# A change to a kernel

A Trainium2 kernel in raw Bass. Each change is traced through the code before it is run; then its result is given, and at the end why.

## The inputs

From the reference program:

~~~python
D_MODEL = 2048
BATCH = 1
SEQ = 256
DEPTH = 1
CTX_LEN = 256
GRID_W = 64
N_MIXERS = 3
MIXER_NA = 0
MIXER_GMLP = 1
MIXER_CONV = 2
NA_HEADS = 16
HEAD_DIM = D_MODEL // NA_HEADS
WIN_H = 8
WIN_W = 16
QROWS = 2
GM_WIDTH = 2 * D_MODEL
GM_GROUPS = 16
GM_GROUP_DIM = GM_WIDTH // GM_GROUPS
GM_CHUNK = 128
FFN_DIM = 5504
N_MOD = 6
EPS = 1e-6
H_A = 8
DQK_A = 128
DV_A = 256
D_A = H_A * DV_A
QK_A = H_A * DQK_A
CHUNK = 64
CONV_K = 4
H_B = 16
D_NOPE = 128
D_ROPE = 64
D_HQK = D_NOPE + D_ROPE
D_VB = 128
D_B = H_B * D_VB
Q_LORA = 512
KV_LORA = 512
Q_BLOCK = 128
ROPE_THETA = 10000.0
NEG_INF = -1e30
SPLIT_SIZES = (QK_A, QK_A, D_A, D_A, H_A, H_A, D_A, Q_LORA, KV_LORA, D_ROPE, D_B, D_MODEL, D_MODEL)
N_IN = sum(SPLIT_SIZES)
_drawn_inputs = setup_inputs
def setup_inputs(seed=0):
    out = dict(first_inputs(seed))
    for name, value in second_inputs(seed + 1).items():
        if name != "x":
            out[name + "_2"] = value
    return out
def setup_inputs(seed=0):
    import zlib
    import numpy as np
    out = dict(_drawn_inputs(seed))
    spreads = {}
    factors = {'norm_mix_g': 8.0,
     'b_ada': 2.739,
     'na_q_g': 8.0,
     'na_k_g': 8.0,
     'na_rpb': 8.0,
     'ffn_conv_b': 8.0,
     'norm_g_2': 8.0,
     'mlstm_norm_g_2': 8.0,
     'q_lat_g_2': 8.0,
     'kv_lat_g_2': 8.0,
     'q_norm_g_2': 8.0,
     'k_norm_g_2': 8.0}
    for name, (base, spread) in spreads.items():
        noise = np.random.default_rng([zlib.crc32(name.encode()), seed]).standard_normal(out[name].shape)
        drawn = base * np.exp(spread * noise) if base else spread * noise
        out[name] = __import__('jax').numpy.asarray(drawn.astype(out[name].dtype))
    for name, factor in factors.items():
        out[name] = (out[name] * factor).astype(out[name].dtype)
    return out
~~~

## The kernel

This version passes the check below. Parts that the changes do not touch are left out, as marked.

~~~python
import numpy as np
import concourse.bass as bass
import concourse.mybir as mybir
F32 = mybir.dt.float32
F32R = mybir.dt.float32r
I32 = mybir.dt.int32
ALU = mybir.AluOpType
ACT = mybir.ActivationFunctionType
AX = mybir.AxisListType.X
T = 256
D = 2048
KC = 16
KB = 1024
NEG = -1.0e30
EPS = 1e-6
ADA_W = 1024
NRAW = 5
NSPL = 3
AHEAD = 2
ADA_PE = (0, 1, 3, 4, 6, 8, 9, 11, 12, 14)
ADA_DVE = (2, 5, 7, 10, 13, 15)
TWO_PI = 2 * np.pi
class Queue:
    def __init__(self, sem):
        self.sem, self.n, self.items, self.seen = sem, 0, [], {}
    def wait(self, toks):
        for t in toks:
            if t is None:
                continue
            if isinstance(t, list):
                self.wait(t)
                continue
            sem, val = t
            if self.seen.get(id(sem), 0) < val:
                self.seen[id(sem)] = val
                self.items.append(lambda e, sem=sem, val=val: e.wait_ge(sem, val))
    def do(self, fn, *toks):
        self.wait(toks)
        self.n += 1
        self.items.append(lambda e: fn(e).then_inc(self.sem, 1))
        return (self.sem, self.n)
    def quiet(self, fn, *toks):
        self.wait(toks)
        self.items.append(fn)
    def dma(self, fn, sem, *toks):
        self.wait(toks)
        self.items.append(lambda e: fn(e).then_inc(sem, 16))
class Side:
    def __init__(self, gen):
        self.gen, self.done = gen, False
    def step(self):
        if not self.done:
            try:
                next(self.gen)
            except StopIteration:
                self.done = True
def tile_plan():
    plan = []
    def ada(col):
        return [("ada", "w_ada", k, 1, [(col, ADA_W)]) for k in range(KC)]
    def mat(w, segs, k0=0, nk=KC):
        width = sum(s[1] for s in segs)
        step = max(1, 1024 // width)
        return [("mat", w, k, min(step, k0 + nk - k), segs) for k in range(k0, k0 + nk, step)]
    def weave(a, b):
        out, n = [], 0
        for i, t in enumerate(a):
            out.append(t)
            while n < len(b) and n * len(a) < (i + 1) * len(b):
                out.append(b[n])
                n += 1
        return out
# ... lines 73 to 89 left out
    for g0, g1, k0, nk in ((0, 11, 0, 22), (11, 22, 22, 21)):
# ... lines 91 to 119 left out
def mla_group(mat, g):
    heads = range(4 * g, 4 * g + 4)
    return (mat("w_uq", [(192 * h + 128, 64) for h in heads], 0, 4)
            + mat("w_uq", [(192 * h, 128) for h in heads], 0, 4)
            + mat("w_ukv", [(256 * h, 128) for h in heads], 0, 4)
            + mat("w_ukv", [(256 * h + 128, 128) for h in heads], 0, 4))
def build(nc, I, out):
    plan = tile_plan()
    base = 16512
    def at(name, shape, dt, kb):
        return nc.alloc_sbuf_tensor_at(name, shape, dt, offset=base + int(kb * KB))
    PE, AC, DV, PO, SP = (Queue(nc.alloc_semaphore(n)) for n in ("s_pe", "s_act", "s_dve", "s_pool", "s_sp"))
    s_const = nc.alloc_semaphore("s_const")
    s_raw = [nc.alloc_semaphore(f"s_raw{i}") for i in range(NRAW)]
    s_pad = nc.alloc_semaphore("s_pad")
    s_bh = [nc.alloc_semaphore(f"s_bh{i}") for i in range(2)]
    s_out = nc.alloc_semaphore("s_out")
# ... lines 137 to 139 left out
    X = at("X", [128, KC, T], F32, 44)
# ... lines 141 to 143 left out
    def const(name, shape, dt=F32):
        n = int(np.prod(shape[1:])) * 4
        t = at(name, shape, dt, used[0])
        used[0] += ((n + 31) // 32 * 32) / KB
        assert used[0] <= 74, (name, used[0])
        return t
    ident = const("ident", [128, 128])
    ones = const("ones", [128, 128])
    means = const("means", [128, 7])
    m2048, m512, m256, m192, m128 = (means[:, n:n + 1] for n in range(5))
    na_mask = const("na_mask", [128, 64])
# ... lines 155 to 158 left out
    MOD = const("MOD", [128, 6, KC])
    MODC = const("MODC", [128, 2, KC])
    bada = const("bada", [128, 6, KC])
    CS = const("CS", [128, 2, KC])
# ... lines 163 to 172 left out
    DIAG = at("DIAG", [128, 4, 128], F32, 74)
# ... lines 174 to 177 left out
    RQ = const("RQ", [128, 2, 8])
    dcol = const("dcol", [128, 6])
    CV = const("CV", [128, 3, 4, 8])
    XHL = at("XHL", [128, 2, KC, 512], F32R, 76)
    XC = at("XC", [128, KC, T], F32, 140)
    OHL = at("OHL", [128, 2, KC, T], F32R, 140)
    QB = [at(f"QB{i}", [128, 2, T], F32, 172 + 10 * i) for i in range(2)]
    KBf = [at(f"KB{i}", [128, 2, 512], F32, 174 + 10 * i) for i in range(2)]
    VB = [at(f"VB{i}", [128, 4, T], F32, 178 + 10 * i) for i in range(2)]
    SB = [at(f"SB{i}", [128, 512], F32, 192 + 2 * i) for i in range(2)]
    BH = [at(f"BH{i}", [128, 6, 64], F32, 196 + 1.5 * i) for i in range(2)]
    PT = at("PT", [128, 4, T], F32, 199)
    SQ = [at(f"SQ{i}", [128, 512], F32, 203 + 2 * i) for i in range(2)]
    RX = at("RX", [128, 512], F32, 190)
    NT = [at(f"NT{i}", [128, 4, T], F32, 172 + 4 * i) for i in range(2)]
    MT = [at(f"MT{i}", [128, T], F32, 180 + i) for i in range(6)]
    padt = at("padt", [120, 2, 128], F32, 192)
    rpbt = at("rpbt", [120, 2, 31], F32, 194)
    FHL = at("FHL", [128, 2, KC, T], F32R, 76)
    HID = at("HID", [128, 2, 22, T], F32R, 108)
    fcw = at("fcw", [128, 86, 3], F32, 152)
    fcb = at("fcb", [128, 86], F32, 153.25)
    CA = [at(f"CA{i}", [128, 2, 512], F32, 154 + 4 * i) for i in range(2)]
    CE = [at(f"CE{i}", [128, 512], F32, 162 + 2 * i) for i in range(2)]
    HHL = at("HHL", [128, 2, KC, T], F32R, 76)
    LAT = at("LAT", [128, 2, 2, 4, T], F32R, 108)
    HA = at("HA", [128, KC, T], F32, 124)
    OB = at("OB", [128, KC, T], F32, 140)
    MQK = [at(f"MQK{i}", [128, 4, T], F32, 156 + 8 * i) for i in range(2)]
    MV = [at(f"MV{i}", [128, 2, 512], F32, 160 + 8 * i) for i in range(2)]
    LQN = [at(f"LQN{i}", [128, 4, T], F32, 156 + 16 * i) for i in range(2)]
    LKN = [at(f"LKN{i}", [128, 4, T], F32, 160 + 16 * i) for i in range(2)]
    LV = [at(f"LV{i}", [128, 2, 512], F32, 164 + 16 * i) for i in range(2)]
    LQR = [at(f"LQR{i}", [128, 2, T], F32, 168 + 16 * i) for i in range(2)]
    LKR = [at(f"LKR{i}", [128, 2, T], F32, 170 + 16 * i) for i in range(2)]
    LTMP = at("LTMP", [128, 4, T], F32, 172)
    MA = at("MA", [128, 2, 128], F32, 185)
    ME = at("ME", [128, 384], F32, 186)
    MP = at("MP", [128, 384], F32, 188)
    MSQ = at("MSQ", [128, 512], F32, 191)
    MN = at("MN", [128, 2, T], F32, 197)
    LS = at("LS", [128, 3, 128], F32, 188)
    LP = at("LP", [128, 3, 128], F32, 189.5)
    SQN = at("SQN", [128, 4, T], F32, 191)
    SQR = at("SQR", [128, 2, T], F32, 195)
    RT = at("RT", [128, 2, T], F32, 197)
    KRT = at("KRT", [128, 2, T], F32, 201)
    CSN = at("CSN", [128, 2, T], F32, 203)
    RG = [at(f"RG{i}", [128, 4, T], F32, 60 + 4 * i) for i in range(2)]
    VHL = at("VHL", [128, 2, KC, T], F32R, 156)
    WHL = at("WHL", [128, 2, KC, T], F32R, 76)
    GA = at("GA", [128, KC, T], F32, 108)
    GB = at("GB", [128, KC, T], F32, 124)
    PG = [nc.alloc_psum_tensor(f"PG{i}", [128, 2, 512], F32) for i in range(2)]
    PS = [nc.alloc_psum_tensor(f"PS{i}", [128, 512], F32) for i in range(4)]
    held = [False] * 4
    class Banks(dict):
        def __setitem__(self, i, t):
            dict.__setitem__(self, i, t)
            held[i] = False
    psf = Banks({i: None for i in range(4)})
    pad_dram = nc.dram_tensor("pad_rpb", [16 * 15 * 128 + 256], F32)
    nconst = [0]
    def load(dst, src, *toks):
        SP.dma(lambda e: e.dma_start(dst, src), s_const, *toks)
        nconst[0] += 16
    def loaded():
        return (s_const, nconst[0])
# ... lines 246 to 253 left out
    t_const = loaded()
# ... lines 255 to 268 left out
        kind, w, k, nk, segs = plan[i]
# ... lines 270 to 282 left out
    def front_one():
# ... lines 284 to 286 left out
        kind, w, k, nk, segs = plan[i]
        s = i % NRAW
        n = nk * sum(x[1] for x in segs)
        src = raw[s][:, 0:n]
# ... lines 291 to 298 left out
        else:
# ... lines 300 to 316 left out
            else:
                first = k == (ADA_DVE[0] if both else 0)
                for acc, c in [(ada_acc[a], 0)] + ([(ada_ctx[a], 1)] if both else []):
                    if first:
                        t = DV.do(lambda e, acc=acc, c=c: e.tensor_scalar(acc[:, :], src, CSs[:, c, k:k + 1], None,
# ... lines 322 to 330 left out
            if k == KC - 1:
                fin = ada_finish(a, col, both, [ada_last[(a, c)] for c in range(1 + both)] + ([row_tok[a]] if both else []))
                state["ada"] += 1
                job = Side(fin)
                ada_jobs[a] = job
                jobs_side.insert(0, job)
                b = state["ada"] % 2
                if ada_jobs[b] is not None:
                    drain(ada_jobs[b])
        state["front"] += 1
        while issue_dma():
            pass
    ada_last = {}
    row_tok = [None, None]
    ada_row = [at(f"ada_row{i}", [2, ADA_W], F32, 164 + 4 * i) for i in range(2)]
    ada_jobs = [None, None]
    ada_ctx = [at(f"ada_ctx{i}", [128, ADA_W], F32, 156 + 4 * i) for i in range(2)]
    def ada_finish(a, col, both, toks):
        j0, c0 = col // D, (col % D) // 128
        nc_ = 1 + both
        for b in range(8):
            for c, acc in enumerate((ada_acc[a], ada_ctx[a])[:nc_]):
                PE.quiet(lambda e, b=b, acc=acc, c=c: e.matmul(
                    PS[3][:, nc_ * b + c:nc_ * b + c + 1], acc[:, 128 * b:128 * b + 128], ones[:, 0:1],
                    start=b == 0 and c == 0, stop=False, skip_group_check=True), toks, psf[3], t_const)
            if both:
                PE.quiet(lambda e, b=b: e.matmul(PS[3][:, 2 * b:2 * b + 2], ada_row[a][:, 128 * b:128 * b + 128],
                                                 ident[0:2, 0:2], start=False, stop=False, skip_group_check=True))
        tp = PE.do(lambda e: e.matmul(PS[3][:, 16:17], ones[:, :], ones[:, 0:1], start=False, stop=True,
                                      skip_group_check=True))
        for c, dst in enumerate((MOD, MODC)[:nc_]):
            td = DV.do(lambda e, dst=dst, c=c: e.tensor_tensor(dst[:, j0, c0:c0 + 8], PS[3][:, c:nc_ * 8:nc_],
                                                               bada[:, j0, c0:c0 + 8], ALU.add), tp)
            mod_tok[(c, col)] = td
        psf[3] = td
        reduce_free[a] = tp
        yield
    def step_sides(k=1):
        for q, n in ((jobs_evac, 1), (jobs_side, k)):
            for _ in range(n):
                while q and q[0].done:
                    q.pop(0)
                if q:
                    q[0].step()
    def until(cond):
        n = 0
        while not cond():
            step_sides()
            n += 1
            assert n < 10000
    def drain(job):
        until(lambda: job.done)
    def drain_all():
        until(lambda: all(j.done for j in jobs_evac + jobs_side))
    def side(gen):
        j = Side(gen)
        jobs_side.append(j)
        return j
    def next_mat():
        b = state["back"]
        while state["front"] < len(plan) and state["mats"] <= b + AHEAD - 1 or state["mats"] <= b:
            front_one()
        while state["front"] < len(plan) and plan[state["front"]][0] == "ada":
            front_one()
        kind, w, k, nk, segs = plan[mat_pos[b]]
        m = b % NSPL
        width = sum(x[1] for x in segs)
        hi = wh[m][:, 0:nk * width].rearrange("p (c n) -> p c n", c=nk)
        lo = wl[m][:, 0:nk * width].rearrange("p (c n) -> p c n", c=nk)
        state["back"] += 1
        return m, hi, lo, k, nk, width, spl_tok[b]
    gset = [0]
    gfree = [None, None]
    gbusy = [False, False]
    def gemm(nk_total, k0, act, t_act, outs, evac, tok_mode=False, sides=1):
        g = gset[0] % 2
        gset[0] += 1
        until(lambda: not gbusy[g])
        ps = PG[g]
        started = set()
        done = 0
        while done < nk_total:
            m, hi, lo, k, nk, width, tok = next_mat()
            for c in range(nk):
                final = done + c == nk_total - 1
                ta = t_act(k + c - k0) if callable(t_act) else t_act
                todo = []
                for bank, dst, sel_ in outs(ps):
                    ah, al = act(k + c - k0)
                    for wx, ax in ((hi, ah), (hi, al), (lo, ah)):
                        st = bank not in started
                        started.add(bank)
                        if tok_mode:
                            l_, r_ = ax[:, sel_[0]:sel_[1]], wx[:, c, :]
                        else:
                            l_, r_ = wx[:, c, sel_[0]:sel_[1]], ax
                        todo.append(lambda e, dst=dst, l_=l_, r_=r_, st=st, sp=final and wx is lo: e.matmul(
                            dst, l_, r_, start=st, stop=sp, skip_group_check=True))
                for n, fn in enumerate(todo):
                    if n == len(todo) - 1 and c == nk - 1:
                        last = PE.do(fn)
                        spl_free[m] = last
                    else:
                        PE.quiet(fn, tok, ta, gfree[g])
                if not (final and c == nk - 1):
                    step_sides(sides)
            done += nk
        gbusy[g] = True
        def rel(t):
            gfree[g] = t
            gbusy[g] = False
        job = Side(evac(ps, last, rel))
        jobs_evac.append(job)
        step_sides(sides)
        return job
    def blocks(n, tlen=T):
        per = 512 // tlen
        def outs(ps):
            return [(j // per, ps[:, j // per, (j % per) * tlen:(j % per) * tlen + tlen], (128 * j, 128 * j + 128))
                    for j in range(n)]
        return outs
    ps_next = [0]
    nbanks = [3]
    def take():
        while True:
            for _ in range(nbanks[0]):
                i = ps_next[0] % nbanks[0]
                ps_next[0] += 1
                if not held[i]:
                    held[i] = True
                    return i
            yield
    def col_sums(dst, items, first, *toks):
        toks = list(toks)
        for a, (lhs, rhs) in enumerate(items):
            PE.quiet(lambda e, lhs=lhs, rhs=rhs, a=a: e.matmul(dst, lhs, rhs, start=first and a == 0, stop=False,
                                                               skip_group_check=True), toks, t_const)
    cv_free = [None, None, None]
    cv_n = [0]
    def rsqrt_cols(src, n, eps, *toks):
        s = cv_n[0] % 3
        cv_n[0] += 1
        v, y, a = CV[:, s, 0, 0:n], CV[:, s, 1, 0:n], CV[:, s, 2, 0:n]
        t = DV.do(lambda e: e.tensor_scalar(v, src, eps, 1.0e38, ALU.add, ALU.min), *toks, cv_free[s])
        t = DV.do(lambda e: e.tensor_scalar(y.bitcast(I32), v.bitcast(I32), -0.5, 1597463007.0, ALU.mult, ALU.add), t)
        for _ in range(3):
            t = DV.do(lambda e: e.scalar_tensor_tensor(out=a, in0=y, scalar=-0.5, in1=y, op0=ALU.mult, op1=ALU.mult), t)
            t = DV.do(lambda e: e.tensor_tensor(a, a, v, ALU.mult), t)
            t = DV.do(lambda e: e.scalar_tensor_tensor(out=y, in0=a, scalar=1.5, in1=y, op0=ALU.add, op1=ALU.mult), t)
        return y, t, s
    diag_free = [None]
    def spread(cols, n, t):
        d = DIAG[:, 0:n, :]
        td = DV.do(lambda e: e.tensor_tensor(d, ident[:, :].unsqueeze(1).to_broadcast([128, n, 128]),
                                             cols.unsqueeze(2).to_broadcast([128, n, 128]), ALU.mult),
                   t, diag_free[0], t_const)
        yield
        i = yield from take()
        tp = PE.do(lambda e: e.matmul(PS[i][:, 0:128 * n], ones[:, :], d.rearrange("p a n -> p (a n)"), start=True,
                                      stop=True), td, psf[i])
        diag_free[0] = tp
        return i, tp, td
    def split(hi, lo, src, toks, shift=None):
        if shift is None:
            ta = AC.do(lambda e: e.activation(hi, src, ACT.Copy), *toks)
            return DV.do(lambda e: e.tensor_tensor(lo, src, hi, ALU.subtract), ta, *toks)
        ta = AC.do(lambda e: e.activation(hi, src, ACT.Identity, bias=shift), *toks)
        return DV.do(lambda e: e.scalar_tensor_tensor(out=lo, in0=src, scalar=shift, in1=hi, op0=ALU.add,
                                                      op1=ALU.subtract), ta, *toks)
    CSs = const("CSs", [128, 2, KC])
    t_cs = AC.do(lambda e: e.activation(CSs[:, :, :], CS[:, :, :], ACT.Silu), t_const)
    t_gq = DV.do(lambda e: e.tensor_scalar(gqk[:, 0:1], gqk[:, 0:1], 128.0 ** -0.5, None, ALU.mult), t_const)
    t_gn = DV.do(lambda e: e.tensor_scalar(gn[:, 0:1], gn[:, 0:1], 192.0 ** -0.5, None, ALU.mult))
    t_gr = DV.do(lambda e: e.tensor_scalar(gr[:, 0:1], gr[:, 0:1], 192.0 ** -0.5, None, ALU.mult))
    tz = PO.do(lambda e: e.memset(padt[:, :, :], 0.0))
    tz = PO.do(lambda e: e.tensor_copy(padt[:, :, 48:79], rpbt[:, :, :]), tz, t_const)
    SP.dma(lambda e: e.dma_start(pad_dram[0:30720].rearrange("(a p n) -> p a n", a=2, n=128), padt[:, :, :]), s_pad, tz)
    SP.dma(lambda e: e.dma_start(X[:, :, :], I["xT"].rearrange("(c p) t -> p c t", p=128)), s_const)
    SP.dma(lambda e: e.dma_start(XC[:, :, :], I["ctxT"].rearrange("(c p) t -> p c t", p=128)), s_const)
    nconst[0] += 32
    t_x = loaded()
    t_pad = (s_pad, 16)
    nt_free = [None, None]
    nt_n = [0]
    def square4(src, tok):
        b = nt_n[0] % 2
        nt_n[0] += 1
        return b, AC.do(lambda e: e.activation(NT[b][:, :, :], src, ACT.Square), tok, nt_free[b])
    def add_squares(i, b, tok, first):
        for c in range(4):
            for t in range(2):
                f = lambda e, b=b, c=c, t=t: e.matmul(PS[i][:, t:t + 1], NT[b][:, c, 128 * t:128 * t + 128], m2048,
                                                      start=first and c == 0 and t == 0, stop=False,
                                                      skip_group_check=True)
                if c == 3 and t == 1:
                    nt_free[b] = PE.do(f)
                else:
                    PE.quiet(f, tok, psf[i], t_const)
        return nt_free[b]
    def finish_norm(i, tp, dst):
        y, t, s = rsqrt_cols(PS[i][:, 0:2], 2, EPS, tp)
        psf[i] = t
        yield
        i, tp, cv_free[s] = yield from spread(y, 2, t)
        t = AC.do(lambda e: e.activation(dst, PS[i][:, 0:T], ACT.Copy), tp)
        psf[i] = t
        return t
    rx_tok = [None, None]
    def first_norm(z, src):
        i = yield from take()
        for g in range(4):
            b, t = square4(src[:, 4 * g:4 * g + 4, :], t_x)
            yield
            tp = add_squares(i, b, t, g == 0)
            yield
        rx_tok[z] = yield from finish_norm(i, tp, RX[:, T * z:T * z + T])
    n0, n1 = side(first_norm(0, X)), side(first_norm(1, XC))
    for _ in range(64):
# ... lines 549 to 558 left out
    def modulated(src, gain, shift, r, hi, lo, out_tok, toks):
        for c in range(KC):
            b = c % 6
            t = DV.do(lambda e, c=c, b=b: e.scalar_tensor_tensor(out=MT[b][:, :], in0=src(c), scalar=gain(c), in1=r,
                                                                 op0=ALU.mult, op1=ALU.mult), toks, mt_free[b])
            out_tok.append(split(hi(c), lo(c), MT[b][:, :], [t], shift(c) if shift else None))
            mt_free[b] = out_tok[-1]
            yield
    def ahead(job, toks):
        def get(k):
            while len(toks) < min(KC, k + 4):
                job.step()
            return toks[k]
        return get
# ... lines 573 to 577 left out
    t_hq = ahead(jx, hx)
    gx, gc_ = ahead(jx, hx), ahead(jc, hc_)
    def t_hk(k):
        return [gx(k), gc_(k)]
    vt = {}
    QF, KF, VF = [None, None], [None, None], [None, None]
    sqf = [None]
    bh_free = [None, None]
    bh_cnt = [0, 0]
# ... lines 587 to 592 left out
    def rev(tile, off, dims):
        return bass.AP(tile, off + 63, dims + [[-1, 64]])
    def q_evac(g, b):
        def evac(ps, tp, rel):
            ta = AC.do(lambda e: e.activation(rev(SQ[0], 0, [[512, 128], [64, 8]]),
                                              ps[:, 0, :].rearrange("p (a n) -> p a n", n=64), ACT.Square),
                       tp, sq_free[0])
            tb = AC.do(lambda e: e.activation(rev(QB[b], 0, [[512, 128], [64, 8]]),
                                              ps[:, 0, :].rearrange("p (a n) -> p a n", n=64), ACT.Copy,
                                              scale=gqk[:, 0:1]), kv_free[b], t_gq, t_h)
            rel(tb)
            yield
            i = yield from take()
            for n in range(4):
                col_sums(PS[i][:, n:n + 1], [(SQ[0][:, 128 * n:128 * n + 128], m128)], n == 0, ta, psf[i])
            sq_free[0] = tp = PE.do(PE.items.pop())
            yield
            y, t, s = rsqrt_cols(PS[i][:, 0:4], 4, EPS, tp)
            psf[i] = t
            t = DV.do(lambda e: e.tensor_copy(RQ[:, b, 0:4], y), t, kv_free[b])
            cv_free[s] = t
            vt[("q", g)] = [t, tb]
        return evac
    def k_evac(g, b):
        def evac(ps, tp, rel):
            ts = []
            for j in range(2):
                ta = AC.do(lambda e, j=j: e.activation(SQ[j][:, :], ps[:, j, :], ACT.Square), tp, sq_free[j])
                tb = AC.do(lambda e, j=j: e.activation(KBf[b][:, j, :], ps[:, j, :], ACT.Copy, scale=gqk[:, 1:2]),
                           kv_free[b], t_h)
                ts.append((ta, tb))
            rel(tb)
            yield
            toks = []
            for j in range(2):
                i = yield from take()
                for n in range(4):
                    col_sums(PS[i][:, n:n + 1], [(SQ[j][:, 128 * n:128 * n + 128], m128)], n == 0, ts[j][0], psf[i])
                sq_free[j] = tp = PE.do(PE.items.pop())
                yield
                y, t, s = rsqrt_cols(PS[i][:, 0:4], 4, EPS, tp)
                psf[i] = t
                i, tp, cv_free[s] = yield from spread(y, 4, t)
                yield
                t = DV.do(lambda e, i=i, j=j: e.tensor_tensor(KBf[b][:, j, :], PS[i][:, :], KBf[b][:, j, :], ALU.mult),
                          tp, ts[j][1])
                psf[i] = t
                toks.append(t)
            vt[("k", g)] = toks
        return evac
    def attention(g, b):
        while ("v", g) not in vt or ("k", g) not in vt:
            yield
        for hh in range(2):
            h = 2 * g + hh
            s = h % 2
            for half in range(2):
                src = bass.AP(pad_dram, (h * 15 + 5 - half) * 128, [[1, 64], [128, 6], [1, 64]])
                SP.dma(lambda e, src=src, s=s, half=half: e.dma_start(BH[s][64 * half:64 * half + 64, :, :], src),
                       s_bh[s], t_pad, bh_free[s])
                bh_cnt[s] += 16
            tb = PO.do(lambda e, s=s: e.tensor_tensor(BH[s][:, :, :], BH[s][:, :, :],
                                                      na_mask[:, :].unsqueeze(1).to_broadcast([128, 6, 64]), ALU.add),
                       (s_bh[s], bh_cnt[s]), t_const)
            yield
            banks, tp, t1_, t2_, tm, tx = [], [], [], [], [], []
            for t in range(2):
                i = yield from take()
                banks.append(i)
                tp.append(PE.do(lambda e, t=t, i=i, hh=hh: e.matmul(
                    PS[i][:, :], QB[b][:, hh, 128 * t:128 * t + 128], KBf[b][:, hh, :], start=True, stop=True),
                    vt[("q", g)], vt[("k", g)], psf[i]))
            yield
            for t, i in enumerate(banks):
                t1_.append(DV.do(lambda e, t=t, i=i, s=s, hh=hh: e.scalar_tensor_tensor(
                    out=SB[t][:, 0:256], in0=PS[i][:, 0:256], scalar=RQ[:, b, 2 * hh + t:2 * hh + t + 1],
                    in1=BH[s][:, 2 - 2 * t:6 - 2 * t, :].rearrange("p a n -> p (a n)"), op0=ALU.mult, op1=ALU.add),
                    tp[t], tb, sb_free[t], t_pad, vt[("q", g)]))
            bh_free[s] = t1_[1]
            yield
            for t, i in enumerate(banks):
# ... lines 674 to 680 left out
                                                               negate=True), t2_[t], t1_[t]))
            yield
            for t in range(2):
                tx.append(AC.do(lambda e, t=t: e.activation(SB[t][:, :], SB[t][:, :], ACT.Exp,
                                                            bias=s1[:, 2 * t:2 * t + 1],
                                                            accum_out=s1[:, 2 * t + 1:2 * t + 2]), tm[t]))
            yield
            te = []
            for t in range(2):
                tr = DV.do(lambda e, t=t: e.reciprocal(s1[:, 4 + t:5 + t], s1[:, 2 * t + 1:2 * t + 2]), tx[t])
                te.append(DV.do(lambda e, t=t: e.tensor_scalar(SB[t][:, :], SB[t][:, :], s1[:, 4 + t:5 + t], None,
                                                               ALU.mult), tr))
            yield
            banks = []
            for t in range(2):
                i = yield from take()
                banks.append(i)
                for kc in range(4):
                    f = lambda e, t=t, kc=kc, i=i: e.transpose(PS[i][:, 128 * kc:128 * kc + 128],
                                                               SB[t][:, 128 * kc:128 * kc + 128], ident[:, :])
                    if kc < 3:
                        PE.quiet(f, te[t], psf[i])
                    else:
                        sb_free[t] = PE.do(f)
            yield
# ... lines 706 to 713 left out
            yield
            i = yield from take()
            for kc in range(4):
                f = lambda e, kc=kc, i=i, hh=hh: e.matmul(PS[i][:, 0:256], VB[b][:, kc, 128 * hh:128 * hh + 128],
                                                          PT[:, kc, :], start=kc == 0, stop=kc == 3)
                if kc < 3:
                    PE.quiet(f, tpt, psf[i], vt[("v", g)])
                else:
                    tp = PE.do(f)
            pt_free[0] = tp
            if hh == 1:
                kv_free[b] = tp
            yield
            td = split(OHL[:, 0, h, :], OHL[:, 1, h, :], PS[i][:, 0:256], [tp, t_h])
            psf[i] = td
            oh_tok[h] = td
            yield
    xact = lambda tl: (lambda k: (XHL[:, 0, k, 0:tl], XHL[:, 1, k, 0:tl]))
    sides = {}
    for g in range(8):
        b = g % 2
        if g >= 2:
            drain(sides[g - 2])
        gemm(KC, 0, xact(256), t_hq, blocks(2), q_evac(g, b))
        gemm(KC, 0, xact(512), t_hk, blocks(2, 512), k_evac(g, b))
        def v_evac(ps, tp, rel, b=b, g=g):
            t = AC.do(lambda e: e.activation(VB[b][:, :, :].rearrange("p (a c) n -> p a (c n)", a=2), ps[:, :, :],
                                             ACT.Copy), tp, kv_free[b], t_h)
            vt[("v", g)] = t
            rel(t)
            yield
        gemm(KC, 0, xact(512), t_hk,
             lambda ps: [(j // 2, ps[:, j // 2, 256 * (j % 2):256 * (j % 2) + 256], (128 * j, 128 * j + 128)) for j in range(4)],
             v_evac, tok_mode=True)
        sides[g] = side(attention(g, b))
    drain_all()
    xt = {}
    def res_evac(g, gate, norm=None):
        def evac(ps, tp, rel):
            toks = []
            for j in range(4):
# ... lines 755 to 762 left out
            rel(toks)
            if norm is not None:
                if g == 0:
                    norm["i"] = yield from take()
                yield
                b, t = square4(X[:, 4 * g:4 * g + 4, :], toks)
                yield
                norm["tp"] = add_squares(norm["i"], b, t, g == 0)
        return evac
    def tail_norm(norm):
        drain_all()
        norm["t"] = None
        def fin():
            norm["t"] = yield from finish_norm(norm["i"], norm["tp"], RX[:, 0:T])
        drain(side(fin()))
        return norm["t"]
    t_oh = [oh_tok[h] for h in range(16)]
    norm1 = {}
    for g in range(4):
        gemm(KC, 0, lambda k: (OHL[:, 0, k, :], OHL[:, 1, k, :]), t_oh, blocks(4), res_evac(g, 2, norm1))
    while state["front"] < len(plan) and plan[state["front"]][0] == "ada":
        front_one()
    tr = tail_norm(norm1)
# ... lines 786 to 796 left out
    ncv = [0]
    hid_tok = {}
    hid_free = [None]
    def up_evac(g, nb, j0):
        def evac(ps, tp, rel):
            bank = [tp, tp]
            b = ncv[0] % 2
            ncv[0] += 1
            blks = [(z * nb + j, z, j, 2 * g + j + 43 * z) for z in range(2) for j in range(nb)]
            toks = []
            def view(blk):
                return ps[:, blk // 2, T * (blk % 2):T * (blk % 2) + T]
            for blk, z, j, ch in blks:
                bank[blk // 2] = AC.do(lambda e, blk=blk, z=z, j=j, ch=ch: e.activation(
                    CA[b][:, z, T * j:T * j + T], view(blk), ACT.Identity, bias=fcb[:, ch:ch + 1],
                    scale=fcw[:, ch, 1:2]), tp, cfree[b], t_fc)
            yield
            for blk, z, j, ch in blks:
                dst = CA[b][:, z, T * j:T * j + T]
                t = DV.do(lambda e, blk=blk, dst=dst, ch=ch: e.scalar_tensor_tensor(
                    out=dst[:, 1:T], in0=view(blk)[:, 0:T - 1], scalar=fcw[:, ch, 0:1], in1=dst[:, 1:T],
                    op0=ALU.mult, op1=ALU.add), bank)
                toks.append(DV.do(lambda e, blk=blk, dst=dst, ch=ch: e.scalar_tensor_tensor(
                    out=dst[:, 0:T - 1], in0=view(blk)[:, 1:T], scalar=fcw[:, ch, 2:3], in1=dst[:, 0:T - 1],
                    op0=ALU.mult, op1=ALU.add), t))
# ... lines 822 to 826 left out
            yield
            t = PO.do(lambda e: e.tensor_tensor(CE[b][:, 0:w], CE[b][:, 0:w], CA[b][:, 1, 0:w], ALU.mult), t)
            yield
            yield
# ... lines 831 to 833 left out
            for j in range(nb):
                hid_tok[2 * g + j] = cfree[b]
        return evac
    hid_free[0] = t_x1
    norm2 = {}
    for g0, g1, k0, nk in ((0, 11, 0, 22), (11, 22, 22, 21)):
        for g in range(g0, g1):
            nb = 2 if g < 21 else 1
            gemm(KC, 0, lambda k: (FHL[:, 0, k, :], FHL[:, 1, k, :]), t_hf, blocks(2 * nb), up_evac(g, nb, k0))
        def t_hid(k, k0=k0):
            until(lambda: k0 + k in hid_tok)
            return hid_tok[k0 + k]
        for g in range(4):
            gemm(nk, k0, lambda k: (HID[:, 0, k, :], HID[:, 1, k, :]), t_hid, blocks(4),
# ... lines 848 to 863 left out
    def position_tables():
     t = DV.do(lambda e: e.tensor_copy(ang, posi[:, :]), t_pos, t_x2)
     t = DV.do(lambda e: e.tensor_scalar(ang, ang, freq[:, 0:1], None, ALU.mult), t)
     MAGIC = 12582912.0
# ... lines 868 to 874 left out
     for z, (shift, add) in enumerate(((0.25, np.pi / 2), (0.0, 0.0))):
# ... lines 876 to 891 left out
    def small_evac(ps, tp, rel):
        ta = AC.do(lambda e: e.activation(KRT[:, 1, :], ps[:, 0, 0:T], ACT.Square), tp, t_x2)
        tb = DV.do(lambda e: e.tensor_scalar(KRT[:, 0, :], ps[:, 0, 0:T], gr[:, 1:2], None, ALU.mult), tp, ta, t_x2)
# ... lines 895 to 907 left out
        G = gates
# ... lines 909 to 935 left out
    def lat_evac(z):
        def evac(ps, tp, rel):
            flat = lambda a: a[:, :, :].rearrange("p (a c) n -> p a (c n)", a=2)
            ta = AC.do(lambda e: e.activation(flat(LSQ), ps[:, :, :], ACT.Square), tp, t_h2, lat_tok.get("sq"))
# ... lines 940 to 964 left out
    LSQ = at("LSQ", [128, 4, T], F32, 176)
# ... lines 966 to 973 left out
    def conv_evac(g, b):
        def evac(ps, tp, rel):
            t0 = []
            for j in range(4):
# ... lines 978 to 1087 left out
        def mv_evac(ps, tp, rel, b=b, g=g):
            t = AC.do(lambda e: e.activation(MV[b][:, :, :], ps[:, :, :], ACT.Copy), tp, mfree[b], t_l)
            mt[("v", g)] = t
            rel(t)
            yield
# ... lines 1093 to 1097 left out
    def gate_evac(g, dst, kind, need=None):
        def evac(ps, tp, rel):
            c = 4 * g
            flat = lambda a: a.rearrange("p (a c) n -> p a (c n)", a=2)
# ... lines 1102 to 1126 left out
    def dtok(dst):
        return ha_tok if dst is HA else ob_tok
# ... lines 1129 to 1138 left out
    def qr_evac(g, b):
        def evac(ps, tp, rel):
            src = ps[:, 0, :].rearrange("p (a n) -> p a n", a=2)
            t2 = AC.do(lambda e: e.activation(SQR[:, :, :], src, ACT.Square), tp, sqr_free[0], t_m, t_ml)
# ... lines 1143 to 1145 left out
            yield
            i = yield from take()
            tp2 = PE.do(lambda e: e.matmul(PS[i][:, :], rot[:, :], LQR[b][:, :, :].rearrange("p a n -> p (a n)"),
                                           start=True, stop=True), t, psf[i])
            yield
            t = DV.do(lambda e: e.tensor_tensor(
                RT[:, :, :], PS[i][:, :].rearrange("p (a n) -> p a n", a=2),
                CSN[:, 1, :].unsqueeze(1).to_broadcast([128, 2, T]), ALU.mult), tp2, tfree.get("RT"), t_ml)
            psf[i] = t
            tq = PO.do(lambda e: e.tensor_tensor(LQR[b][:, :, :], LQR[b][:, :, :],
                                                 CSN[:, 0, :].unsqueeze(1).to_broadcast([128, 2, T]), ALU.mult), tp2)
            yield
            yield
            t = DV.do(lambda e: e.tensor_tensor(LQR[b][:, :, :], LQR[b][:, :, :], RT[:, :, :], ALU.add), t, tq)
            tfree["RT"] = t
            lt[("qr", g)] = t
        return evac
    def nope_evac(g, b, z):
        dstn = LQN[b] if z == 0 else LKN[b]
        def evac(ps, tp, rel):
# ... lines 1166 to 1170 left out
            yield
            i = yield from take()
            for j in range(4):
                for n in range(2):
                    cs = slice(128 * n, 128 * n + 128)
                    if z == 0:
                        rr = (SQR[:, j // 2, cs], means[:, 5 + j % 2:6 + j % 2])
                    else:
                        rr = (KRT[:, 1, cs], means[:, 5:6])
                    col_sums(PS[i][:, 2 * j + n:2 * j + n + 1], [(SQN[:, j, cs], m192), rr], j == 0 and n == 0, ta,
                             lt[("qrsq", g)] if z == 0 else krx["sq"], psf[i])
                yield
            PE.quiet(lambda e: e.matmul(PS[i][:, 8:9], ones[:, :], ones[:, 0:1], start=False, stop=True,
                                        skip_group_check=True))
            sqn_free[0] = tp = PE.do(PE.items.pop())
            if z == 0:
                sqr_free[0] = tp
            yield
            y, t, s = rsqrt_cols(PS[i][:, 0:8], 8, EPS, tp)
            psf[i] = t
            if z == 0:
                t = DV.do(lambda e: e.tensor_copy(RQ[:, b, :], y), t, lfree[b])
                cv_free[s] = t
                lt[("n", 0, g)] = [tn, t]
                return
            toks = []
            for half in range(2):
                yield
                i, tp, cv_free[s] = yield from spread(y[:, 4 * half:4 * half + 4], 4, t)
                yield
                v = lambda x, i=i: PS[i][:, :].rearrange("p (a n) -> p a n", a=2)
                toks.append(DV.do(lambda e, half=half, v=v: e.tensor_tensor(
                    LKN[b][:, 2 * half:2 * half + 2, :], v(0), LKN[b][:, 2 * half:2 * half + 2, :], ALU.mult), tp, tn))
                for p in range(2):
                    p0 = 64 * p
                    tz_ = DV.do(lambda e, half=half, p=p, p0=p0, i=i: e.tensor_tensor(
                        LKR[b][p0:p0 + 64, half, :], PS[i][p0:p0 + 64, T * p:T * p + T], KRT[p0:p0 + 64, 0, :], ALU.mult),
                        tp, krx["rot"], lfree[b])
                    toks.append(tz_)
                psf[i] = tz_
            lt[("n", 1, g)] = toks
        return evac
    def mla(g, b):
        while ("v", g) not in lt or ("n", 1, g) not in lt:
            yield
        LSf = LS[:, :, :].rearrange("p a n -> p (a n)")
        LPf = LP[:, :, :].rearrange("p a n -> p (a n)")
        for hh in range(4):
            h = 4 * g + hh
            p0 = 64 * (hh % 2)
            i = yield from take()
            qn, kn = LQN[b][:, hh, :], LKN[b][:, hh, :]
            qr, kr = LQR[b][p0:p0 + 64, hh // 2, :], LKR[b][p0:p0 + 64, hh // 2, :]
            toks = [lt[("n", 0, g)], lt[("n", 1, g)], lt[("qr", g)], psf[i]]
            for n_, (dst, qs, n) in enumerate(((slice(0, 256), slice(128, 256), 256), (slice(256, 384), slice(0, 128), 128))):
                PE.quiet(lambda e, i=i, dst=dst, qs=qs, n=n, n_=n_, qn=qn, kn=kn: e.matmul(
                    PS[i][:, dst], qn[:, qs], kn[:, 0:n], start=n_ == 0, stop=False, skip_group_check=True), toks)
                f = lambda e, i=i, dst=dst, qs=qs, n=n, n_=n_, qr=qr, kr=kr: e.matmul(
                    PS[i][:, dst], qr[:, qs], kr[:, 0:n], start=False, stop=n_ == 1, skip_group_check=True)
                if n_ == 0:
                    PE.quiet(f)
                else:
                    tp = PE.do(f)
# ... lines 1234 to 1243 left out
            yield
            m1 = DV.do(lambda e: e.tensor_reduce(s1[:, 8:9], LSf[:, 0:256], AX, ALU.max, negate=True), t1_, t2_)
            m2 = DV.do(lambda e: e.tensor_reduce(s1[:, 9:10], LSf[:, 256:384], AX, ALU.max, negate=True), t1_)
            yield
            e1 = AC.do(lambda e: e.activation(LSf[:, 0:256], LSf[:, 0:256], ACT.Exp, bias=s1[:, 8:9],
                                              accum_out=s1[:, 10:11]), m1, m2)
            e2 = AC.do(lambda e: e.activation(LSf[:, 256:384], LSf[:, 256:384], ACT.Exp, bias=s1[:, 9:10],
                                              accum_out=s1[:, 11:12]), m2)
            yield
            r = DV.do(lambda e: e.reciprocal(s1[:, 12:14], s1[:, 10:12]), e1, e2)
            n1 = DV.do(lambda e: e.tensor_scalar(LSf[:, 0:256], LSf[:, 0:256], s1[:, 12:13], None, ALU.mult), r)
            n2 = DV.do(lambda e: e.tensor_scalar(LSf[:, 256:384], LSf[:, 256:384], s1[:, 13:14], None, ALU.mult), r)
            yield
            i = yield from take()
            for n_, blk in enumerate((2, 0, 1)):
                f = lambda e, i=i, n_=n_, blk=blk: e.transpose(PS[i][:, 128 * n_:128 * n_ + 128], LS[:, blk, :], ident[:, :])
                if n_ < 2:
                    PE.quiet(f, n1, n2, psf[i])
                else:
                    tp = PE.do(f)
            tfree["ls"] = tp
            yield
            tc_ = AC.do(lambda e, i=i: e.activation(LPf, PS[i][:, 0:384], ACT.Copy), tp, tfree.get("lp"), krx["gates"],
                        t_m, t_ml)
            psf[i] = tc_
            yield
            i = yield from take()
            PE.quiet(lambda e, i=i, hh=hh: e.matmul(PS[i][:, 0:256], LV[b][:, 0, 128 * hh:128 * hh + 128], LPf[:, 0:256],
                                                    start=True, stop=False, skip_group_check=True), tc_, lt[("v", g)], psf[i])
            tp = PE.do(lambda e, i=i, hh=hh: e.matmul(PS[i][:, 128:256], LV[b][:, 1, 128 * hh:128 * hh + 128],
                                                      LPf[:, 256:384], start=False, stop=True, skip_group_check=True))
            tfree["lp"] = tp
            if hh == 3:
# ... lines 1277 to 1282 left out
    for g in range(6):
        b = g % 2
        if g < 4:
            if g >= 2:
                drain(lsides[g - 2])
            gemm(4, 0, lact(0), t_l, blocks(2), qr_evac(g, b), sides=2)
            gemm(4, 0, lact(0), t_l, blocks(4), nope_evac(g, b, 0), sides=2)
            gemm(4, 0, lact(1), t_l, blocks(4), nope_evac(g, b, 1), sides=2)
            def lv_evac(ps, tp, rel, b=b, g=g):
                t = AC.do(lambda e: e.activation(LV[b][:, :, :], ps[:, :, :], ACT.Copy), tp, lfree[b])
                lt[("v", g)] = t
                rel(t)
                yield
# ... lines 1296 to 1301 left out
    def drain_sides():
        until(lambda: all(j.done for j in jobs_side))
    drain_sides()
    t_lm = (PE.sem, PE.n)
    def split_gen(dst, src, need, toks, out_tok):
        for c in range(0, KC, 2):
            while need(c) is None or need(c + 1) is None:
                yield
            out_tok.append(split(dst[:, 0, c:c + 2, :], dst[:, 1, c:c + 2, :], src[:, c:c + 2, :],
                                 [need(c), need(c + 1), toks]))
            yield
    def splitting(dst, src, need, toks):
        out_tok = []
        side(split_gen(dst, src, need, toks, out_tok))
        def get(k):
            until(lambda: len(out_tok) > k // 2)
            return out_tok[k // 2]
        return get, out_tok
# ... lines 1320 to 1322 left out
    def mul_evac(g, first):
        def evac(ps, tp, rel):
            toks = []
            for j in range(2):
# ... lines 1327 to 1355 left out
    def out_evac(g):
        def evac(ps, tp, rel):
            toks = []
            for j in range(2):
                c = 4 * g + 2 * j
                src = ps[:, j, :].rearrange("p (a n) -> p a n", a=2)
                t = DV.do(lambda e, c=c, src=src: e.tensor_tensor(X[:, c:c + 2, :], src, X[:, c:c + 2, :], ALU.add), tp, t_h2)
                toks.append(t)
                SP.dma(lambda e, c=c: e.dma_start(out[128 * c:128 * c + 256, :].rearrange("(a p) t -> p a t", p=128),
                                                  X[:, c:c + 2, :]), s_out, t)
            rel(toks)
            yield
# ... lines 1368 to 1370 left out
    drain_all()
    SP.wait([(s_out, 16 * 8)])
    assert state["back"] == len(mat_pos) and state["front"] == len(plan)
    with nc.Block() as block:
        for name, q in (("tensor", PE), ("scalar", AC), ("vector", DV), ("gpsimd", PO), ("sync", SP)):
            def emit(e, q=q):
                for item in q.items:
                    item(e)
            {"tensor": block.tensor, "scalar": block.scalar, "vector": block.vector, "gpsimd": block.gpsimd,
             "sync": block.sync}[name](emit)
def constants():
    c = {"ident": np.eye(128), "ones": np.ones((128, 128))}
    c["means"] = np.tile(1.0 / np.array([2048, 512, 256, 192, 128, 192, 192]), (128, 1))
# ... lines 1384 to 1400 left out
    f = np.tile(f, 4)
    c["freq"] = np.stack([f, f], 1)
    return {n: np.ascontiguousarray(v, np.float32) for n, v in c.items()}
def kernel(**inputs):
# ... lines 1405 to 1407 left out
    def cols(v, n):
        return v.reshape(n, 128).T
    arr = {
# ... lines 1411 to 1422 left out
        "g_rope": np.tile(np.stack([a["q_norm_g_2"][0, 128:], a["k_norm_g_2"][0, 128:]], 1), (2, 1)),
# ... lines 1424 to 1432 left out
    for name, v in arr.items():
        v = np.ascontiguousarray(v)
        arrays[f"in_{name}"] = v
        aps[name] = nc.dram_tensor(f"in_{name}", v.shape, mybir.dt.from_np(v.dtype), kind="ExternalInput").ap()
    out = nc.dram_tensor("out_T", [D, T], F32, kind="ExternalOutput").ap()
# ... lines 1438 to 1441 left out
~~~

## The check

Each version is built for the chip and then run in the instruction-level simulator with its race detector on. The run must end, and the outputs must be finite and agree with the reference within bounds. A version can fail by a data race, a semaphore race, a deadlock, NaN or inf, wrong values, a read of memory that it has not written, or a refusal by the build. The simulator fills memory that was never written with NaN and refuses most reads of bytes that still belong to an earlier tile.

## Change 1, to the kernel above

~~~diff
--- before.py
+++ after.py
@@ -16,7 +16,7 @@
 ADA_W = 1024
 NRAW = 5
 NSPL = 3
-AHEAD = 2
+AHEAD = 3
 ADA_PE = (0, 1, 3, 4, 6, 8, 9, 11, 12, 14)
 ADA_DVE = (2, 5, 7, 10, 13, 15)
 TWO_PI = 2 * np.pi
@@ -348,6 +348,8 @@
     def ada_finish(a, col, both, toks):
         j0, c0 = col // D, (col % D) // 128
         nc_ = 1 + both
+        if not both:
+            yield from pause(2)
         for b in range(8):
             for c, acc in enumerate((ada_acc[a], ada_ctx[a])[:nc_]):
                 PE.quiet(lambda e, b=b, acc=acc, c=c: e.matmul(
@@ -402,7 +404,7 @@
     gset = [0]
     gfree = [None, None]
     gbusy = [False, False]
-    def gemm(nk_total, k0, act, t_act, outs, evac, tok_mode=False, sides=1):
+    def gemm(nk_total, k0, act, t_act, outs, evac, tok_mode=False, sides=1, every=1):
         g = gset[0] % 2
         gset[0] += 1
         until(lambda: not gbusy[g])
@@ -432,7 +434,7 @@
                         spl_free[m] = last
                     else:
                         PE.quiet(fn, tok, ta, gfree[g])
-                if not (final and c == nk - 1):
+                if not (final and c == nk - 1) and (done + c) % every == 0:
                     step_sides(sides)
             done += nk
         gbusy[g] = True
@@ -479,12 +481,15 @@
             t = DV.do(lambda e: e.scalar_tensor_tensor(out=y, in0=a, scalar=1.5, in1=y, op0=ALU.add, op1=ALU.mult), t)
         return y, t, s
     diag_free = [None]
+    def pause(n):
+        for _ in range(n):
+            yield
     def spread(cols, n, t):
         d = DIAG[:, 0:n, :]
         td = DV.do(lambda e: e.tensor_tensor(d, ident[:, :].unsqueeze(1).to_broadcast([128, n, 128]),
                                              cols.unsqueeze(2).to_broadcast([128, n, 128]), ALU.mult),
                    t, diag_free[0], t_const)
-        yield
+        yield from pause(3)
         i = yield from take()
         tp = PE.do(lambda e: e.matmul(PS[i][:, 0:128 * n], ones[:, :], d.rearrange("p a n -> p (a n)"), start=True,
                                       stop=True), td, psf[i])
@@ -640,20 +645,28 @@
                 toks.append(t)
             vt[("k", g)] = toks
         return evac
+    bh_tok = {}
+    def load_bias(h):
+        s = h % 2
+        for half in range(2):
+            src = bass.AP(pad_dram, (h * 15 + 5 - half) * 128, [[1, 64], [128, 6], [1, 64]])
+            PO.dma(lambda e, src=src, half=half: e.dma_start(BH[s][64 * half:64 * half + 64, :, :], src),
+                   s_bh[s], t_pad, bh_free[s])
+            bh_cnt[s] += 16
+        bh_tok[h] = PO.do(lambda e: e.tensor_tensor(BH[s][:, :, :], BH[s][:, :, :],
+                                                    na_mask[:, :].unsqueeze(1).to_broadcast([128, 6, 64]), ALU.add),
+                          (s_bh[s], bh_cnt[s]), t_const)
     def attention(g, b):
         while ("v", g) not in vt or ("k", g) not in vt:
             yield
         for hh in range(2):
             h = 2 * g + hh
             s = h % 2
-            for half in range(2):
-                src = bass.AP(pad_dram, (h * 15 + 5 - half) * 128, [[1, 64], [128, 6], [1, 64]])
-                SP.dma(lambda e, src=src, s=s, half=half: e.dma_start(BH[s][64 * half:64 * half + 64, :, :], src),
-                       s_bh[s], t_pad, bh_free[s])
-                bh_cnt[s] += 16
-            tb = PO.do(lambda e, s=s: e.tensor_tensor(BH[s][:, :, :], BH[s][:, :, :],
-                                                      na_mask[:, :].unsqueeze(1).to_broadcast([128, 6, 64]), ALU.add),
-                       (s_bh[s], bh_cnt[s]), t_const)
+            if h == 0:
+                load_bias(0)
+            if h < 15:
+                load_bias(h + 1)
+            tb = bh_tok[h]
             yield
             banks, tp, t1_, t2_, tm, tx = [], [], [], [], [], []
             for t in range(2):
@@ -690,7 +703,7 @@
                 tr = DV.do(lambda e, t=t: e.reciprocal(s1[:, 4 + t:5 + t], s1[:, 2 * t + 1:2 * t + 2]), tx[t])
                 te.append(DV.do(lambda e, t=t: e.tensor_scalar(SB[t][:, :], SB[t][:, :], s1[:, 4 + t:5 + t], None,
                                                                ALU.mult), tr))
-            yield
+            yield from pause(3)
             banks = []
             for t in range(2):
                 i = yield from take()
@@ -734,7 +747,7 @@
         b = g % 2
         if g >= 2:
             drain(sides[g - 2])
-        gemm(KC, 0, xact(256), t_hq, blocks(2), q_evac(g, b))
+        gemm(KC, 0, xact(256), t_hq, blocks(2), q_evac(g, b), every=2)
         gemm(KC, 0, xact(512), t_hk, blocks(2, 512), k_evac(g, b))
         def v_evac(ps, tp, rel, b=b, g=g):
             t = AC.do(lambda e: e.activation(VB[b][:, :, :].rearrange("p (a c) n -> p a (c n)", a=2), ps[:, :, :],
@@ -806,6 +819,7 @@
             toks = []
             def view(blk):
                 return ps[:, blk // 2, T * (blk % 2):T * (blk % 2) + T]
+            yield
             for blk, z, j, ch in blks:
                 bank[blk // 2] = AC.do(lambda e, blk=blk, z=z, j=j, ch=ch: e.activation(
                     CA[b][:, z, T * j:T * j + T], view(blk), ACT.Identity, bias=fcb[:, ch:ch + 1],
@@ -1253,7 +1267,7 @@
             r = DV.do(lambda e: e.reciprocal(s1[:, 12:14], s1[:, 10:12]), e1, e2)
             n1 = DV.do(lambda e: e.tensor_scalar(LSf[:, 0:256], LSf[:, 0:256], s1[:, 12:13], None, ALU.mult), r)
             n2 = DV.do(lambda e: e.tensor_scalar(LSf[:, 256:384], LSf[:, 256:384], s1[:, 13:14], None, ALU.mult), r)
-            yield
+            yield from pause(3)
             i = yield from take()
             for n_, blk in enumerate((2, 0, 1)):
                 f = lambda e, i=i, n_=n_, blk=blk: e.transpose(PS[i][:, 128 * n_:128 * n_ + 128], LS[:, blk, :], ident[:, :])
~~~

### Trace

1. The diff, hunk by hunk.
 - `AHEAD` goes 2→3: the front runs further ahead over the wh/wl slots (`NSPL = 3`), and ada tiles are fronted earlier.
 - `ada_finish`: two empty yields when `not both`, before its PS[3] matmuls.
 - `gemm` gains `every`: fewer calls to `step_sides`.
 - `pause(n)` is new, and `spread` waits three yields between the DIAG write and its reader.
 - `load_bias` is new: BH DMAs move from SP to PO, one head early, on s_bh and BH[s].
 - `attention`: pause(3) before the SB transposes.
 - The q gemm passes `every=2`.
 - `up_evac`: a yield before its first ACT reads of `ps`.
 - `mla`: pause(3) before the LS transposes.

2. AHEAD. The loop is `state["mats"] <= b + AHEAD - 1`, now `mats <= b + 2`, so mats b, b+1 and b+2 are fronted before mat b is multiplied. Mat b+2 takes slot (b+2)%3, the slot of mat b-1. Is the release of b-1 recorded by then? In `gemm`, `last = PE.do(fn)` and `spl_free[m] = last` run at the last matmul of a tile, before the next `next_mat()`. At b=0 the fronted slots are 0, 1, 2, all fresh. At b=1, mat 3 takes slot 0 and spl_free[0] is mat 0's token. At b=20, mat 22 takes slot 1, which mat 19 released. Near the end `front < len(plan)` stops the loop. AHEAD=3 is therefore the largest value for which three slots suffice. The line of `front_one` that waits on spl_free is left out; the printed side supplies the right token.

3. Ada with the pause. Could the accumulator of a paused job be overwritten? For ada n the set is presumably a = n%2 (that line is left out). At its end `state["ada"] += 1`, `b = state["ada"] % 2` and `drain(ada_jobs[b])` finishes job n-1, which owns the other set. Ada n+1 then starts on a set whose `reduce_free` is written. Ada n+2 reuses a only after job n is drained at the end of ada n+1. After the pause the body emits matmuls and DVE reads with no yield until `psf[3] = td`, so PS[3] is used in one piece. `toks` is evaluated at creation and holds older tokens.

4. Consumers of MOD. The readers of `mod_tok` are in left-out lines, one of them in `res_evac`. The printed barriers are `drain_all()` after the attention loop and again in `tail_norm`, which follows the loop that fronts remaining ada tiles. A job fronted before either point is complete there, pause or not. Larger AHEAD makes tiles earlier, never later. A bare lookup elsewhere cannot be excluded from the print.

5. `pause` is defined below `ada_finish`, but it is a closure variable read when the generator is stepped. The first printed stepping comes after both `first_norm` sides are made, below the definition. No unbound name is met.

6. DIAG in `spread`. td waits `diag_free[0]`, which is only updated when tp is emitted, now three yields later. Could a second `spread` write DIAG in between? `step_sides` steps only `q[0]` of each queue, so two users would have to sit at both heads. Printed users: `k_evac` and `nope_evac` on jobs_evac, `finish_norm` on jobs_side. While `k_evac` runs, the side, if any, is `attention` or an `ada_finish` job, with no spread in the printed part of either. While `nope_evac` runs, the side is `mla`, likewise. `finish_norm` runs before the first gemms or inside `tail_norm` after `drain_all()`. The pairs are disjoint as printed. Whether `mlstm`, `lat_evac` or `conv_evac` call it is left out, and that is the residual risk.

7. Within one `spread`, y stays in slot s until td, which is emitted before the pause; in `nope_evac` with `z == 1` the same y must also survive the first spread's pause, for the second one. Only `cv_free[s]` is recorded late. Slot s returns after three further `rsqrt_cols`, which would all have to come from the other queue within that window; no printed pair does so. PSUM banks are released by `psf[i] = t` before `spread`, so no bank is held across the pause there.

8. BH prefetch. Order for h=0: load_bias(0), load_bias(1). For h=1: load_bias(2). For h=7: load_bias(8). For h=14: load_bias(15). For h=15: none. Every `bh_tok[h]` therefore exists before `tb = bh_tok[h]`. Overwrite question: load_bias(2) at head 1 writes BH[0], last read by head 0's DVE pair. `bh_free[0] = t1_[1]` was set in head 0, and t1_[1] is the later of the two in the DVE's FIFO. Heads of different g do not interleave, because attention(g) stays ahead of every later attention in `jobs_side` until done. At h=8, load_bias(9) waits bh_free[1] from head 7. Those DVE readers also waited tb, so the Pool add is finished too.

9. s_bh counts. Load 0 brings s_bh[0] to 32 and Pool waits 32; load 2 waits 64; load 14, the eighth on that semaphore, waits 256. Can a wait for 32 be met by increments of load 2? Pool itself passes the wait at 32 before it issues load 2, so only load 0's increments exist. The Trainium skill's DMA page warns about two DMAs sharing one semaphore; here only the full sum of both halves is awaited, so partial fills prove harmless.

10. Legality and first bytes. A plain copy from the POOL queue is a legal software-generated DMA by that page; both sides are DRAM and SBUF, with no cast or transpose. BH spans 196 to 199 KiB; padt (192–193), rpbt (from 194), RX and SQ lie elsewhere. `t_pad` orders the read of pad_dram. The highest element is 230*128+126+640 = 30206, inside the 30720 written.

11. The removed SP waits. SP no longer waits bh_free or t_pad through these DMAs. `Queue.wait` suppresses only values already waited on that queue, so later SP work re-emits what it asks for. SB overlaps padt, and its first DVE write names `t_pad` itself.

12. Deadlock. A token exists only after its producer was appended, so Pool's waits on DVE point backwards; PO's new waits make no cycle. `drain(sides[g - 2])` still precedes reuse of b, and extra yields stay far below 10000 steps.

13. The remaining pauses. In `attention`, SB and s1 belong to one running job, and `banks` from the score step is a list replaced after the pause. In `mla` the same holds for LS, with `tfree["ls"]` set after the transposes and the g-2 job drained before reuse. In `up_evac`, evacs run one at a time, `rel` still comes after the reads, and `gbusy[g]` stays True across the new yield. `t_hid` runs `until` on hid_tok, so each half is emitted before its consumer. `every=2` on 16 chunks steps at 0, 2, …, 14 and changes no token.

14. Weighing. No fault was found in the printed lines. The riskiest new access is the early BH write for head h+1, closed by `bh_free[s]` inside `load_bias` and the single running attention job. What remains open is the longer DIAG window if a left-out side calls `spread`, and a left-out `mod_tok` lookup. The forecast is a pass.

Verdict before the run: it passes the check (chance of passing: 83 in 100).

### Result

The version failed with a data race.

~~~text
PsumBankConflict: PSUM bank conflict (core 0): PE WRITE(PS3) and the earlier DVE READ(PS3) both use PSUM bank 7, partitions 0-31, and nothing orders them: the earlier instruction is DVE instruction #1957 and engine PE is only synchronized with DVE instructions through #1955.
Prior Instruction I-28133 : DVE TensorScalarPtr out=[dt.float32@LS_152_set+256:[[384, 128], [1, 128]]] in=[dt.float32@PS3_set+256:[[512, 128], [1, 128]], dt.float32@RQ_90_set+6:[[16, 128], [1, 1]], dt.float32@caus_q_67_set:[[128, 128], [1, 128]]] op0=AluOpType.mult reverse0=False op1=AluOpType.add reverse1=False apply_transpose=False is_tensor_scalar_addr=False is_scalar_tensor_tensor=True is_tensor_tensor_scan=False negate_second_output=False  update:S[s_dve]++1
Current Instruction I-14961 :  PE Matmult out=[dt.float32@PS3_set+8:[[512, 128], [1, 1]]] in=[dt.float32@ones_64_set:[[128, 128], [1, 1]], dt.float32@ones_64_set:[[128, 128], [1, 128]]] start_tensor_calc=False stop_tensor_calc=True tile_size=(128, 128) tile_position=(0, 0)  update:S[s_pe]++1
~~~

## Trying a fix

PE's matmul into `PS3_set+8` has nothing ordering it after DVE #1957, which reads PS3 into LS; PE knows DVE only through #1955. Column 8, `stop=True` and the `s_pe` update identify the closing matmul of `nope_evac`. Its lambda reads `i` when the block is emitted. For `z == 1`, `i, tp, cv_free[s] = yield from spread(...)` has rebound `i` by then, so this matmul, queued with the column sums, writes the bank of the last spread, at that time held by `mla`. Its waits cover only the bank first taken. The slip is older; the added yields, likely `pause(3)` in `spread` and `mla`, shift the round robin so that it shows. The lambda must bind its bank when queued. Waiting on PS3 would leave the wrong target. Other printed lambdas bind `i` or never see it rebound after queueing.

~~~diff
--- before.py
+++ after.py
@@ -1195,5 +1195,5 @@
                              lt[("qrsq", g)] if z == 0 else krx["sq"], psf[i])
                 yield
-            PE.quiet(lambda e: e.matmul(PS[i][:, 8:9], ones[:, :], ones[:, 0:1], start=False, stop=True,
+            PE.quiet(lambda e, i=i: e.matmul(PS[i][:, 8:9], ones[:, :], ones[:, 0:1], start=False, stop=True,
                                         skip_group_check=True))
             sqn_free[0] = tp = PE.do(PE.items.pop())
~~~

The closing matmul now writes column 8 of the bank whose columns 0 to 7 hold the sums. That bank is held, and `psf[i]` was waited before the sums, so no `mla` read can meet it. `rsqrt_cols` reads only columns 0 to 7, so no value changes, and no wait or slot is added. The remaining risk is a later fault hidden behind this stop, such as the longer DIAG window or a late-bound name in left-out lines. A pass is likely. Chance of passing: 88 in 100.

The patched version passed the check.

The pass confirms that binding `i` at queueing removes the conflict and exposes no further failure in the check; a chip did not run the patched version. It does not show which yields moved the banks; the try marks that as likely. The patch cures the fault, adds no wait and gives up nothing. "so no value changes" holds for the sums only: the stray matmul could also alter column 8 of the foreign bank. No printed line shows another place to mend.

## Why change 1 failed

The rule that decides the case comes from the code: queue items run only in the final `nc.Block()`, so a lambda without `i=i` takes the value that the generator ends with, while the tokens passed beside it are fixed at once. For `z == 0` the generator returns with `i` unchanged. What protected the kernel before the change was likely the bank rotation of `take()`; which bank the matmul hit there is not shown. The printed `nbanks = [3]` would keep `take()` off bank 3; the line that must raise it before this part is left out, and the message shows PS3 in use. A chip can be harmed by the fault: the Trainium skill's PSUM page says that accesses by two engines to one bank and quadrant at the same time raise an error and can corrupt reads.

The trace in hindsight. Step 6 was too narrow, and step 7 missed the case. Step 6 listed `nope_evac` as a user of `spread` and asked only about DIAG; step 7 then said that no bank is held across the pause, which is true of tokens but assumes that every queued matmul names the bank it was queued for. No step quoted the closing matmul of `nope_evac`. Its neighbours show the contrast: `k_evac` writes `lambda e, i=i, j=j`, the `LKR` product in the same function binds `i=i`, and `col_sums` receives an already sliced `dst`.

Step 14 named the early BH write as the riskiest access and the DIAG window as the open one; the message concerns neither, and the patched version passes with both as the change left them. The recounted numbers hold: 32, 64 and 256 on s_bh, element 30206, and steps at 0 to 14 with `every=2`.

To carry over. When a change adds yields to generators that rotate PSUM banks, check every deferred lambda for a bank index that is rebound later in the same generator: its waits were chosen for the old bank, and a shifted rotation can expose the mismatch.
